# Sharing the write-back of the 16×16 lane inverses to DRAM between the SP and Activation DMA queues in the RWKV recurrence

A Trainium2 kernel in raw Bass, reviewed for correctness before it was run.

## The reference

~~~python
import math
import jax, jax.numpy as jnp
from jax import lax
import numpy as np
D_MODEL = 1024
BATCH = 1
SEQ = 256
DEPTH = 2
GRID_W = 64
CTX_LEN = 256
N_EVEN = (DEPTH + 1) // 2
N_ODD = DEPTH // 2
DN_ALPHA = (2 * DEPTH) ** 0.25
DN_BETA = (8 * DEPTH) ** -0.25
LN_EPS = 1e-6
D_FF = 2816
HY_W = D_MODEL // 2
HY_ORDER = 2
HY_IN = (HY_ORDER + 1) * HY_W
HY_EMB = 33
HY_FO = 64
HY_TARGET = 1e-2
HY_FAST = 0.3
HY_SLOW = 1.5
RW_W = D_MODEL - HY_W
RW_N = 64
RW_H = RW_W // RW_N
RW_DECAY_LORA = 64
RW_A_LORA = 64
RW_GATE_LORA = 128
RW_GN_EPS = 64e-5
RW_IN = 3 * RW_W + 2 * RW_DECAY_LORA + 2 * RW_A_LORA + RW_GATE_LORA
EV_IN = HY_IN + RW_IN
GLA_H = 4
GLA_DK = D_MODEL // 2
GLA_DV = D_MODEL
GLA_HK = GLA_DK // GLA_H
GLA_HV = GLA_DV // GLA_H
GLA_GATE_LORA = 16
GLA_NORMALIZER = 16.0
GLA_CHUNK = 64
GLA_EPS = 1e-5
OD_IN = 2 * GLA_DK + 2 * GLA_DV + 2 * GLA_GATE_LORA
kernel_name = "hyena_rwkv7_gla_prefix_trunk"
def split_sizes(z, sizes):
    idx = [sum(sizes[:i + 1]) for i in range(len(sizes) - 1)]
    return jnp.split(z, idx, axis=-1)
def layer_norm(h, g, b):
    hf = h.astype(jnp.float32)
    mu = jnp.mean(hf, -1, keepdims=True)
    var = jnp.mean(jnp.square(hf - mu), -1, keepdims=True)
    return ((hf - mu) * lax.rsqrt(var + LN_EPS)).astype(h.dtype) * g + b
def modulate(h, shift, scale):
    return h * (1 + scale) + shift
def post_norm_residual(h, y, gate, weight, g, b):
    return layer_norm(DN_ALPHA * h + weight * gate * y, g, b)
def swiglu(h, wg, wu, wd):
    return (jax.nn.silu(h @ wg) * (h @ wu)) @ wd
def neighbours(z):
    zp = jnp.pad(z, ((0, 0), (1, 1), (0, 0)))
    return zp[:, :-2], zp[:, 2:]
def conv3_centered(z, w, b):
    prev, nxt = neighbours(z)
    return prev * w[0] + z * w[1] + nxt * w[2] + b
def raster_to_columns(z):
    B, T = z.shape[:2]
    rows = T // GRID_W
    return z.reshape(B, rows, GRID_W, *z.shape[2:]).swapaxes(1, 2).reshape(z.shape)
def columns_to_raster(z):
    B, T = z.shape[:2]
    rows = T // GRID_W
    return z.reshape(B, GRID_W, rows, *z.shape[2:]).swapaxes(1, 2).reshape(z.shape)
def hyena_filters(L, w1, b1, f1, w2, b2, f2, w3):
    f32 = jnp.float32
    t = jnp.linspace(0.0, 1.0, L, dtype=f32)[:, None]
    bands = (HY_EMB - 1) // 2
    w = 2.0 * math.pi * jnp.arange(L, dtype=f32)[:, None] / L
    f = jnp.linspace(1e-4, bands - 1, bands, dtype=f32)[None, :]
    z = jnp.concatenate([t, jnp.cos(f * w), -jnp.sin(f * w)], axis=-1)
    h = jnp.sin(f1 * (z @ w1 + b1))
    h = jnp.sin(f2 * (h @ w2 + b2))
    h = (h @ w3).astype(f32).reshape(L, HY_ORDER, 2, HY_W)
    deltas = jnp.linspace(math.log(HY_TARGET) / HY_SLOW, math.log(HY_TARGET) / HY_FAST, HY_W, dtype=f32)
    window = jnp.exp(-t * jnp.abs(deltas))
    return h * window[:, None, None, :]
def bidir_long_conv(u, h_fwd, h_bwd, skip):
    L = u.shape[1]
    k = jnp.concatenate([h_fwd, jnp.zeros_like(h_fwd[:1]), h_bwd[:0:-1]], axis=0)
    uf = u.astype(jnp.float32)
    y = jnp.fft.irfft(jnp.fft.rfft(uf, n=2 * L, axis=1) * jnp.fft.rfft(k, n=2 * L, axis=0)[None],
                      n=2 * L, axis=1)[:, :L]
    return y + uf * skip
def hyena_segment(zh, conv_w, conv_b, filt, skip):
    zh = conv3_centered(zh, conv_w, conv_b)
    v, x1, x2 = jnp.split(zh, 3, axis=-1)
    y = x1.astype(jnp.float32) * bidir_long_conv(v, filt[:, 0, 0], filt[:, 0, 1], skip[0])
    y = x2.astype(jnp.float32) * bidir_long_conv(y, filt[:, 1, 0], filt[:, 1, 1], skip[1])
    return y.astype(zh.dtype)
def rwkv_prepare(zr, mu, w0, w_up, a0, a_up, g_up, k_k, k_a):
    f32 = jnp.float32
    B, T, _ = zr.shape
    prev, nxt = neighbours(zr)
    zr = zr + mu * (0.5 * (prev + nxt) - zr)
    r, k, v, wdf, wdb, adf, adb, gd = split_sizes(
        zr, [RW_W, RW_W, RW_W, RW_DECAY_LORA, RW_DECAY_LORA, RW_A_LORA, RW_A_LORA, RW_GATE_LORA])
    heads = lambda t: t.astype(f32).reshape(B, T, RW_H, RW_N)
    g = jax.nn.sigmoid(gd) @ g_up
    kk = heads(k * k_k)
    kk = kk / jnp.maximum(jnp.sqrt(jnp.sum(kk * kk, -1, keepdims=True)), 1e-12)
    dirs = []
    for d, (wd, ad) in enumerate(((wdf, adf), (wdb, adb))):
        w_log = -jax.nn.softplus(-(w0[d] + jnp.tanh(wd) @ w_up[d]).astype(f32)) - 0.5
        decay = jnp.exp(-jnp.exp(w_log))
        a = jax.nn.sigmoid((a0[d] + ad @ a_up[d]).astype(f32))
        kd = k.astype(f32) * (1 + (a - 1) * k_a)
        dirs.append((heads(decay), heads(kd), heads(a)))
    return heads(r), heads(v), kk, g, dirs
def rwkv7_scan(r, decay, k, v, kk, a, s0, reverse):
    def step(S, inp):
        r_t, w_t, k_t, v_t, kk_t, a_t = inp
        sa = jnp.einsum('bhvk,bhk->bhv', S, -kk_t)
        S = (S * w_t[:, :, None, :] + sa[..., None] * (kk_t * a_t)[:, :, None, :]
             + v_t[..., None] * k_t[:, :, None, :])
        return S, jnp.einsum('bhvk,bhk->bhv', S, r_t)
    xs = tuple(jnp.moveaxis(t, 1, 0) for t in (r, decay, k, v, kk, a))
    S, out = lax.scan(step, s0, xs, reverse=reverse)
    return jnp.moveaxis(out, 0, 1), S
def rwkv_bidir(prep, inits):
    r, v, kk, _, dirs = prep
    o_sum, k_sum, finals = 0.0, 0.0, []
    for d, ((decay, kd, a), s0) in enumerate(zip(dirs, inits)):
        o, S = rwkv7_scan(r, decay, kd, v, kk, a, s0, reverse=(d == 1))
        o_sum = o_sum + o
        k_sum = k_sum + kd
        finals.append(S)
    return o_sum, k_sum, tuple(finals)
def rwkv_readout(o, prep, k_sum, r_k, gn_g, gn_b):
    r, v, _, g, _ = prep
    B, T = o.shape[:2]
    mu = jnp.mean(o, -1, keepdims=True)
    var = jnp.mean(jnp.square(o - mu), -1, keepdims=True)
    y = ((o - mu) * lax.rsqrt(var + RW_GN_EPS)).reshape(B, T, RW_W) * gn_g + gn_b
    bonus = jnp.sum(r * k_sum * r_k, -1, keepdims=True) * v
    return (y + bonus.reshape(B, T, RW_W)) * g
def even_mixer(u_ctx, u_lat, w_in, w_out, conv_w, conv_b, f_w1, f_b1, f_freq1, f_w2, f_b2, f_freq2, f_w3,
               skip, mu, w0, w_up, a0, a_up, g_up, k_k, k_a, r_k, gn_g, gn_b, ctx_out):
    z_ctx, z_lat = u_ctx @ w_in, u_lat @ w_in
    def hyena(z):
        filt = hyena_filters(z.shape[1], f_w1, f_b1, f_freq1, f_w2, f_b2, f_freq2, f_w3)
        return hyena_segment(z[..., :HY_IN], conv_w, conv_b, filt, skip)
    p_ctx = rwkv_prepare(z_ctx[..., HY_IN:], mu, w0, w_up, a0, a_up, g_up, k_k, k_a)
    p_lat = rwkv_prepare(z_lat[..., HY_IN:], mu, w0, w_up, a0, a_up, g_up, k_k, k_a)
    s0 = jnp.zeros((z_ctx.shape[0], RW_H, RW_N, RW_N), jnp.float32)
    o_ctx, ks_ctx, fin_ctx = rwkv_bidir(p_ctx, (s0, s0))
    o_lat, ks_lat, _ = rwkv_bidir(p_lat, fin_ctx)
    y_lat = jnp.concatenate([hyena(z_lat).astype(u_lat.dtype),
                             rwkv_readout(o_lat, p_lat, ks_lat, r_k, gn_g, gn_b).astype(u_lat.dtype)], -1) @ w_out
    y_ctx = None
    if ctx_out:
        y_ctx = jnp.concatenate([hyena(z_ctx).astype(u_ctx.dtype),
                                 rwkv_readout(o_ctx, p_ctx, ks_ctx, r_k, gn_g, gn_b).astype(u_ctx.dtype)], -1) @ w_out
    return y_ctx, y_lat
def gla_prepare(z, g_up, g_b):
    f32 = jnp.float32
    B, T, _ = z.shape
    q, k, v, gdf, gdb, og = split_sizes(z, [GLA_DK, GLA_DK, GLA_DV, GLA_GATE_LORA, GLA_GATE_LORA, GLA_DV])
    logs = [(jax.nn.log_sigmoid((gd @ g_up[d] + g_b[d]).astype(f32)) / GLA_NORMALIZER).reshape(B, T, GLA_H, GLA_HK)
            for d, gd in enumerate((gdf, gdb))]
    q = q.astype(f32).reshape(B, T, GLA_H, GLA_HK) * GLA_HK ** -0.5
    k = k.astype(f32).reshape(B, T, GLA_H, GLA_HK)
    v = v.astype(f32).reshape(B, T, GLA_H, GLA_HV)
    return q, k, v, logs, og
def gla_chunked(q, k, v, g, s0):
    B, T, H, K = q.shape
    V = v.shape[-1]
    C = GLA_CHUNK
    n = T // C
    ch = lambda t: t.reshape(B, n, C, H, t.shape[-1]).transpose(0, 1, 3, 2, 4)
    q, k, v, g = ch(q), ch(k), ch(v), ch(g)
    b = jnp.cumsum(g, axis=3)
    b_ref = b[:, :, :, C // 2:C // 2 + 1]
    b_last = b[:, :, :, -1:]
    scores = jnp.einsum('bnhck,bnhsk->bnhcs', q * jnp.exp(b - b_ref), k * jnp.exp(b_ref - b))
    lower = jnp.tril(jnp.ones((C, C), bool))
    o_intra = jnp.einsum('bnhcs,bnhsv->bnhcv', jnp.where(lower, scores, 0.0), v)
    q_in = q * jnp.exp(b)
    k_out = k * jnp.exp(b_last - b)
    d_last = jnp.exp(b_last[:, :, :, 0])
    def step(S, inp):
        qc, kc, vc, dc = inp
        o = jnp.einsum('bhck,bhkv->bhcv', qc, S)
        S = S * dc[..., None] + jnp.einsum('bhck,bhcv->bhkv', kc, vc)
        return S, o
    S, o_inter = lax.scan(step, s0, tuple(jnp.moveaxis(t, 1, 0) for t in (q_in, k_out, v, d_last)))
    o = o_intra + jnp.moveaxis(o_inter, 0, 1)
    return o.transpose(0, 1, 3, 2, 4).reshape(B, T, H, V), S
def gla_bidir(q, k, v, logs, inits):
    flip = lambda t: jnp.flip(t, axis=1)
    o_f, S_f = gla_chunked(q, k, v, logs[0], inits[0])
    o_b, S_b = gla_chunked(flip(q), flip(k), flip(v), flip(logs[1]), inits[1])
    return o_f + flip(o_b), (S_f, S_b)
def gla_readout(o, og, norm_g):
    B, T = o.shape[:2]
    y = o * lax.rsqrt(jnp.mean(jnp.square(o), -1, keepdims=True) + GLA_EPS) * norm_g
    return y.reshape(B, T, GLA_DV) * jax.nn.silu(og.astype(jnp.float32))
def odd_mixer(u_ctx, u_lat, w_in, w_out, g_up, g_b, norm_g, ctx_out):
    qc, kc, vc, lc, ogc = gla_prepare(u_ctx @ w_in, g_up, g_b)
    ql, kl, vl, ll, ogl = gla_prepare(u_lat @ w_in, g_up, g_b)
    s0 = jnp.zeros((u_ctx.shape[0], GLA_H, GLA_HK, GLA_HV), jnp.float32)
    o_ctx, fin_ctx = gla_bidir(qc, kc, vc, lc, (s0, s0))
    o_lat, _ = gla_bidir(raster_to_columns(ql), raster_to_columns(kl), raster_to_columns(vl),
                         [raster_to_columns(t) for t in ll], fin_ctx)
    o_lat = columns_to_raster(o_lat)
    y_lat = gla_readout(o_lat, ogl, norm_g).astype(u_lat.dtype) @ w_out
    y_ctx = None
    if ctx_out:
        y_ctx = gla_readout(o_ctx, ogc, norm_g).astype(u_ctx.dtype) @ w_out
    return y_ctx, y_lat
def setup_inputs(seed: int = 0) -> dict:
    key = jax.random.key(seed)
    ks = iter(jax.random.split(key, 48))
    f32 = jnp.float32
    D, F, NE, NO = D_MODEL, D_FF, N_EVEN, N_ODD
    def nrm(shape, scale):
        return scale * jax.random.normal(next(ks), shape, f32)
    def near(shape, center, spread):
        return center + spread * jax.random.normal(next(ks), shape, f32)
    return {
        "x": nrm((BATCH, SEQ, D), 1.0),
        "c": nrm((BATCH, D), 1.0),
        "ctx": nrm((BATCH, CTX_LEN, D), 1.0),
        "c_ctx": nrm((D,), 1.0),
        "ada_w": nrm((DEPTH, D, 9 * D), 0.5 * D ** -0.5),
        "ada_b": nrm((DEPTH, 9 * D), 0.02),
        "ln_g": near((DEPTH, 3, D), 1.0, 0.02),
        "ln_b": nrm((DEPTH, 3, D), 0.02),
        "ffn_wg": nrm((DEPTH, 2, D, F), D ** -0.5),
        "ffn_wu": nrm((DEPTH, 2, D, F), D ** -0.5),
        "ffn_wd": nrm((DEPTH, 2, F, D), DN_BETA * F ** -0.5),
        "ev_w_in": nrm((NE, D, EV_IN), D ** -0.5),
        "ev_w_out": nrm((NE, D, D), DN_BETA * D ** -0.5),
        "hy_conv_w": nrm((NE, 3, HY_IN), 3 ** -0.5),
        "hy_conv_b": nrm((NE, HY_IN), 0.02),
        "hy_f_w1": nrm((NE, HY_EMB, HY_FO), HY_EMB ** -0.5),
        "hy_f_b1": nrm((NE, HY_FO), 0.1),
        "hy_f_freq1": near((NE, HY_FO), 1.0, 0.02),
        "hy_f_w2": nrm((NE, HY_FO, HY_FO), HY_FO ** -0.5),
        "hy_f_b2": nrm((NE, HY_FO), 0.1),
        "hy_f_freq2": near((NE, HY_FO), 1.0, 0.02),
        "hy_f_w3": nrm((NE, HY_FO, 2 * HY_ORDER * HY_W), 0.1 * HY_FO ** -0.5),
        "hy_skip": nrm((NE, HY_ORDER, HY_W), 0.5),
        "rw_mu": jax.random.uniform(next(ks), (NE, RW_IN), f32),
        "rw_w0": jax.random.uniform(next(ks), (NE, 2, RW_W), f32, -2.0, 1.0),
        "rw_w_up": nrm((NE, 2, RW_DECAY_LORA, RW_W), 0.5 * RW_DECAY_LORA ** -0.5),
        "rw_a0": nrm((NE, 2, RW_W), 0.5),
        "rw_a_up": nrm((NE, 2, RW_A_LORA, RW_W), 0.5 * RW_A_LORA ** -0.5),
        "rw_g_up": nrm((NE, RW_GATE_LORA, RW_W), RW_GATE_LORA ** -0.5),
        "rw_k_k": near((NE, RW_W), 0.85, 0.02),
        "rw_k_a": near((NE, RW_W), 1.0, 0.02),
        "rw_r_k": nrm((NE, RW_H, RW_N), 0.1),
        "rw_gn_g": near((NE, RW_W), 1.0, 0.02),
        "rw_gn_b": nrm((NE, RW_W), 0.02),
        "od_w_in": nrm((NO, D, OD_IN), D ** -0.5),
        "od_w_out": nrm((NO, GLA_DV, D), DN_BETA * GLA_DV ** -0.5),
        "gla_g_up": nrm((NO, 2, GLA_GATE_LORA, GLA_DK), GLA_GATE_LORA ** -0.5),
        "gla_g_b": nrm((NO, 2, GLA_DK), 0.5),
        "gla_norm_g": near((NO, GLA_HV), 1.0, 0.02),
    }
def reference(x, c, ctx, c_ctx, ada_w, ada_b, ln_g, ln_b, ffn_wg, ffn_wu, ffn_wd, ev_w_in, ev_w_out,
              hy_conv_w, hy_conv_b, hy_f_w1, hy_f_b1, hy_f_freq1, hy_f_w2, hy_f_b2, hy_f_freq2, hy_f_w3, hy_skip,
              rw_mu, rw_w0, rw_w_up, rw_a0, rw_a_up, rw_g_up, rw_k_k, rw_k_a, rw_r_k, rw_gn_g, rw_gn_b,
              od_w_in, od_w_out, gla_g_up, gla_g_b, gla_norm_g):
    h_lat, h_ctx = x, ctx
    s_lat = jax.nn.silu(c)[:, None, :]
    s_ctx = jax.nn.silu(c_ctx)[None, None, :]
    for l in range(DEPTH):
        last = l == DEPTH - 1
        m_lat = jnp.split(s_lat @ ada_w[l] + ada_b[l], 9, axis=-1)
        m_ctx = jnp.split(s_ctx @ ada_w[l] + ada_b[l], 9, axis=-1)
        h_lat = post_norm_residual(
            h_lat, swiglu(modulate(h_lat, m_lat[0], m_lat[1]), ffn_wg[l, 0], ffn_wu[l, 0], ffn_wd[l, 0]),
            m_lat[2], 0.5, ln_g[l, 0], ln_b[l, 0])
        h_ctx = post_norm_residual(
            h_ctx, swiglu(modulate(h_ctx, m_ctx[0], m_ctx[1]), ffn_wg[l, 0], ffn_wu[l, 0], ffn_wd[l, 0]),
            m_ctx[2], 0.5, ln_g[l, 0], ln_b[l, 0])
        u_lat = modulate(h_lat, m_lat[3], m_lat[4])
        u_ctx = modulate(h_ctx, m_ctx[3], m_ctx[4])
        if l % 2 == 0:
            e = l // 2
            y_ctx, y_lat = even_mixer(
                u_ctx, u_lat, ev_w_in[e], ev_w_out[e], hy_conv_w[e], hy_conv_b[e], hy_f_w1[e], hy_f_b1[e],
                hy_f_freq1[e], hy_f_w2[e], hy_f_b2[e], hy_f_freq2[e], hy_f_w3[e], hy_skip[e], rw_mu[e], rw_w0[e],
                rw_w_up[e], rw_a0[e], rw_a_up[e], rw_g_up[e], rw_k_k[e], rw_k_a[e], rw_r_k[e], rw_gn_g[e], rw_gn_b[e],
                ctx_out=not last)
        else:
            o = l // 2
            y_ctx, y_lat = odd_mixer(u_ctx, u_lat, od_w_in[o], od_w_out[o], gla_g_up[o], gla_g_b[o],
                                     gla_norm_g[o], ctx_out=not last)
        h_lat = post_norm_residual(h_lat, y_lat, m_lat[5], 1.0, ln_g[l, 1], ln_b[l, 1])
        h_lat = post_norm_residual(
            h_lat, swiglu(modulate(h_lat, m_lat[6], m_lat[7]), ffn_wg[l, 1], ffn_wu[l, 1], ffn_wd[l, 1]),
            m_lat[8], 0.5, ln_g[l, 2], ln_b[l, 2])
        if not last:
            h_ctx = post_norm_residual(h_ctx, y_ctx, m_ctx[5], 1.0, ln_g[l, 1], ln_b[l, 1])
            h_ctx = post_norm_residual(
                h_ctx, swiglu(modulate(h_ctx, m_ctx[6], m_ctx[7]), ffn_wg[l, 1], ffn_wu[l, 1], ffn_wd[l, 1]),
                m_ctx[8], 0.5, ln_g[l, 2], ln_b[l, 2])
    return h_lat
_drawn_inputs = setup_inputs
def setup_inputs(seed=0):
    import zlib
    import numpy as np
    out = dict(_drawn_inputs(seed))
    spreads = {}
    factors = {'ctx': 3.973,
     'c_ctx': 5.332,
     'ada_b': 5.362,
     'hy_conv_b': 36.884,
     'hy_f_b1': 6.895,
     'hy_f_freq1': 8.0,
     'hy_f_b2': 7.623,
     'hy_f_freq2': 49.105,
     'rw_w0': 3.888,
     'rw_w_up': 8.0,
     'rw_a0': 6.002,
     'rw_a_up': 7.528,
     'rw_k_k': 8.0,
     'rw_k_a': 8.0,
     'rw_r_k': 3.135,
     'rw_gn_g': 50.191,
     'rw_gn_b': 40.788,
     'gla_g_up': 4.473,
     'gla_g_b': 3.257,
     'gla_norm_g': 41.405}
    for name, (base, spread) in spreads.items():
        noise = np.random.default_rng([zlib.crc32(name.encode()), seed]).standard_normal(out[name].shape)
        drawn = base * np.exp(spread * noise) if base else spread * noise
        out[name] = __import__('jax').numpy.asarray(drawn.astype(out[name].dtype))
    for name, factor in factors.items():
        out[name] = (out[name] * factor).astype(out[name].dtype)
    return out
~~~

## The kernel before

This version passed the check below.

Parts that the change does not touch are left out, as marked.

~~~python
import math
from contextlib import ExitStack
import numpy as np
import concourse.bass as bass
from concourse import mybir
F32 = mybir.dt.float32
F32R = mybir.dt.float32r
U8 = mybir.dt.uint8
ALU = mybir.AluOpType
ACT = mybir.ActivationFunctionType
P = 128
D = 1024
KT = D // P
SEG = 256
NT = 2 * SEG
DEPTH = 2
F = 2816
FT = F // P
GRID_W = 64
ROWS = SEG // GRID_W
ALPHA = (2 * DEPTH) ** 0.25
LN_EPS = 1e-6
HW = 512
CT = HW // P
ZT = 27
HY_EMB, HY_FO = 33, 64
GN_EPS = 64e-5
GLA_EPS = 1e-5
GLA_N = 16.0
HK, HV = 128, 256
DECAY = math.exp(-0.5)
R = 2
PIECE = 1024
PIECES = 4
EVEN_PIECES = [4] * 6 + [3]
ODD_PIECES = [4, 1, 4, 4, 4, 4, 4]
FA = 12
SLOT = 4096
SUBS = 3 * DEPTH
Z_RING = 6
ARENA = 45568
LEVELS = 7
AC = 384
AN = 3 * D // AC
ADA_IN = {0: (1, 2), 2: (3, 4), 3: (5, None)}
ADA_AFTER = ((2, 3, 4, 5, 6, 7, 8, 9), (1, 2, 3, 4, 5, 6, 7, 8))
ADA_START = (40448, 0, 3072, 6144, 9216, 12288, 18688, 21760)
PAR = {}
# ... lines 49 to 63 left out
M_UP, M_LO, M_STRICT, M_GLA = 0, LEVELS, 2 * LEVELS, 2 * LEVELS + 4
LANE_LEVELS = 4
LANE = 1 << LANE_LEVELS
PE_LEVELS = LEVELS - LANE_LEVELS
SQUARE = P * P + P
# ... lines 69 to 107 left out
NMASK = 2 * LEVELS + 6
# ... lines 109 to 112 left out
TWO_PI = 2 * math.pi
PI_A = _round_bits(TWO_PI, 10)
PI_B = _round_bits(TWO_PI - PI_A, 11)
PI_C = TWO_PI - PI_A - PI_B
MAGIC = 1.5 * 2.0 ** 23
def plan():
# ... lines 119 to 129 left out
    pieces = 0
    for n, (phase, count, each) in enumerate(items):
        chunks.setdefault(phase, []).append(n)
        piece0.setdefault(phase, pieces)
# ... lines 134 to 138 left out
def program(nc, A, K, out):
    chunks, piece0, arrival, holder = plan()
    with ExitStack() as ctx:
        def sb(name, n, dt=F32, parts=P):
            return ctx.enter_context(nc.sbuf_tensor(name, [parts, n], dt))
        h_kept = nc.dram_tensor("h_kept", (P, KT * NT), F32).ap()
        strict_kept = nc.dram_tensor("strict_kept", (16 * SQUARE,), F32).ap()
        inverse_kept = nc.dram_tensor("inverse_kept", (32 * SQUARE,), F32).ap()
# ... lines 147 to 174 left out
        psum = ctx.enter_context(nc.psum_tensor("psum", [P, 8, 512], F32))
# ... lines 176 to 191 left out
        def S(name):
            if name not in sems:
                sems[name] = ctx.enter_context(nc.semaphore(name))
# ... lines 195 to 203 left out
        SPAN = 2 * (AN - 1) + 32
# ... lines 205 to 213 left out
        TOK_RING = 5
# ... lines 215 to 225 left out
        FILT_BANK = ((0, 1, 3, 4, 5), (6, 7, 3, 4, 5))
# ... lines 227 to 250 left out
        PAIRS = ((2, 3), (6, 7))
        SPARE = (2, 3, 6, 7)
        gn_sq, gn_rstd = big[:, 0:2048], big[:, 2048:4096]
        kd1_factor = arena[:, 18432:20480]
        three = lambda ap: ap.rearrange("p (c t) -> p c t", t=NT)
        zr, zk, zv = big[:, 12 * NT:16 * NT], big[:, 16 * NT:20 * NT], big[:, 20 * NT:24 * NT]
        sgw = [big[:, 0:2048], big[:, 2048:4096]]
        aa = [big[:, 4096:6144], arena[:, 20480:22528]]
        kd = [arena[:, 22528:24576], zk]
        oacc = arena[:, 40448:42496]
        state = arena[:, 42496:43008].rearrange("p (d c v) -> p d c v", d=2, c=CT)
        gate, kk = arena[:, 22528:24576], arena[:, 16384:18432]
        ar = arena[:, 0:4096].rearrange("p (b d c a t) -> p b d c a t", b=2, d=2, c=CT, a=2)
        bk0 = [at.rearrange("p (d c t) -> p d c t", d=2, c=CT) for at in (arena[:, 18432:19456], h[:, 2048:3072])]
        bk1 = arena[:, 19456:20480].rearrange("p (d c t) -> p d c t", d=2, c=CT)
        bkt = arena[:, 4096:6144].rearrange("p (d a c) -> p d a c", d=2, a=2)
        nm = arena[:, 6144:9216].rearrange("p (d h a t) -> p d h a t", d=2, h=4, a=3)
        nm_of = arena[:, 6144:9216].rearrange("p (d c e a t) -> p d c e a t", d=2, c=2, e=2, a=3)
        def taken(groups):
            return 2 * groups + 2 * min(groups, 6)
        def chunk_of(d, j):
            return j if d == 0 else j ^ 1
        def strict_by_half(gi):
            if gi % 4 == 2:
                flat = big[:, chunk_of(0, 0) * P:chunk_of(0, 0) * P + 1]
                apart = 4 * NT + (chunk_of(1, 0) - chunk_of(0, 0)) * P
                return bass.AP(tensor=flat.tensor, offset=flat.offset,
                               ap=[flat.ap[0], [apart, 2], [2 * NT, 2], [NT, 2], [1, P]])
            home = h[:, gi // 2 % 2 * 1024:(gi // 2 % 2 + 1) * 1024] if gi % 2 else arena[:, 9216:10240]
            return home.rearrange("p (d c e t) -> p d c e t", d=2, c=2, e=2)
        def strict_bank(gi):
            return 2 if gi in (2, 3) or (gi > 3 and gi % 2 == 0) else 0
        def strict_of(gi, d, hh):
            return strict_by_half(gi)[:, d, hh // 2, hh % 2]
        lane_n, lane_v, lane_p = h[:, 3072:3328], h[:, 3328:3584], h[:, 3584:4096]
        def square_rows(kept, first_, n):
            return kept[first_ * SQUARE:(first_ + n) * SQUARE].rearrange("(q x) -> q x", q=n)[:, 0:P * P]\
                .rearrange("q (p t) -> p q t", t=P)
        def square_blocks(kept, first_, n):
            v_ = kept[first_ * SQUARE:(first_ + n) * SQUARE].rearrange("(l x) -> l x", l=8 * n)
            return v_[:, 0:LANE * P].rearrange("l (r t) -> l r t", t=P)[:, :, 0:LANE]
        def lane_block(ap, m, row, col, order):
            step = {"q": 2 * m * (LANE + 1), "r": LANE, "c": 1, "-": 0}
            flat = ap[:, row * LANE + col:row * LANE + col + 1]
            count = {"q": LANE // (2 * m)}
            return bass.AP(tensor=flat.tensor, offset=flat.offset,
                           ap=[flat.ap[0]] + [[step[o], count.get(o, m)] for o in order])
        tu_homes = (arena[:, 10240:12288], arena[:, 43008:45056])
        tus = [at.rearrange("p (k d h t) -> p d k h t", k=2, d=2, h=4)
               for at in tu_homes]
        zs = arena[:, 12288:13312].rearrange("p (d h t) -> p d h t", d=2, h=4)
        xs = arena[:, 13312:14336].rearrange("p (d a h v) -> p d a h v", d=2, a=2, h=4)
        vt = arena[:, 14336:16384].rearrange("p (b c) -> p b c", b=4)
        decays = [[at.rearrange("p (c t) -> p c t", c=CT) for at in (arena[:, 38912:39424], arena[:, 39424:39936],
                                                                      rs[:, 0:512])],
                  [at.rearrange("p (c t) -> p c t", c=CT) for at in (tmp[:, 0:512], tmp[:, 512:1024],
                                                                      arena[:, 45056:45568])]]
        half = small[:, 64:96].rearrange("p (d c n) -> p d c n", d=2, c=CT)
        edec = small[:, 96:128].rearrange("p (d c n) -> p d c n", d=2, c=CT)
        carry = small[:, 32:64].rearrange("p (d c n) -> p d c n", d=2, c=CT)
        g_up_late = zk[:, 0:512]
        w_out_first = big[:, 4096:4096 + SLOT]
        def blocks(ap, m, which):
            lead = " ".join("abc"[:len(ap.shape) - 2])
            return ap.rearrange(f"p {lead} (g s m) -> p {lead} g s m", s=2, m=m)[(slice(None),) * (len(ap.shape)) + (which,)]
        def packed(ap, m):
            return ap.rearrange("p (g m) -> p g m", m=m)
        gq = big[:, 0:1024].rearrange("p (c t) -> p c t", c=4)
        gk = big[:, 1024:3072].rearrange("p (c t) -> p c t", c=4)
        gvt = big[:, 3072:7168].rearrange("p (b c) -> p b c", b=4)
        gog = big[:, 7168:9216].rearrange("p (c t) -> p c t", c=8)
        ggd = big[0:32, 9216:9728]
        lga = [big[:, 9728:11776], big[:, 11776:13824]]
        lgb = [arena[:, 24576:26624], arena[:, 41984:44032]]
        gcs = [at.rearrange("p (c t) -> p c t", c=4) for at in lga]
        gg = [at.rearrange("p (c t) -> p c t", c=4) for at in lgb]
        quarter = lambda ap: ap.rearrange("p (c t) -> p c t", c=4)
        kout = [quarter(lgb[0][:, 0:1024]), quarter(arena[:, 44032:45056])]
        kh = [quarter(lgb[0][:, 1024:2048]), quarter(lga[0][:, 0:1024])]
        qh = [quarter(lga[0][:, 1024:2048]), quarter(lgb[1][:, 0:1024])]
        pair_of = lambda ap: ap.rearrange("p (b c) -> p b c", b=2)
        kot = [pair_of(big[:, 0:1024]), pair_of(lgb[1][:, 1024:2048])]
        kht = [pair_of(lgb[0][:, 0:1024]), pair_of(arena[:, 44032:45056])]
# ... lines 334 to 340 left out
        TURNS = [(len(OD_TILES) + n) % 8 for n in range(8)]
# ... lines 342 to 368 left out
        XCHUNK = lambda d, n: n if d == 0 else 3 - n
        def segments(g):
            return (0, 1) if g < 4 else (1,)
        U_BASE = [KT * (g + (g > 1) + (g > 4)) for g in range(SUBS)]
        FFN = (0, 2, 3, 5)
        LAST = 4
# ... lines 375 to 411 left out
        def _(sp):
# ... lines 413 to 421 left out
            def load_up(phase, g, c0, c):
# ... lines 423 to 425 left out
                free(n)
                for a_, w in enumerate((A["ffn_wg"], A["ffn_wu"])):
                    sp.dma_start(dst[:, a_], w[l, i].rearrange("(k p) f -> p k f", p=P)
                                 [:, :, (c0 + c) * 256:(c0 + c + 1) * 256]).then_inc(S(f"slot{n % R}"), 16)
# ... lines 430 to 436 left out
            def load_cols(phase, g, w, blocks_, c0=0, home=None):
                v = w.rearrange("(k p) n -> p k n", p=P)
                for c, (at, m) in enumerate(blocks_, c0):
                    n = chunks[phase, g][c]
                    free(n)
# ... lines 442 to 482 left out
                ada(gb, 6)
                down_b(0)
                ada(gb, 7)
                down_b(1)
                down_b(2)
            def take_back(gi):
                if gi >= 2:
                    sp.wait_ge(S("sa_mm"), 2 * (gi - 1))
                dst = tu_homes[gi % 2].rearrange("p (q t) -> p q t", t=P)
                src = square_rows(inverse_kept, 16 * (gi % 2), 16)
                for at in (slice(0, 64), slice(64, P)) if gi >= 2 else (slice(0, P),):
                    sp.dma_start(dst[at, :, at], src[at, :, at]).then_inc(S(f"tu_in{gi % 2}"), 16)
            def inverse_blocks():
                sp.wait_ge(S("h_ready"), 2 * KT)
                sp.dma_start(h_kept, h[:, :]).then_inc(S("h_moves"), 16)
                sp.wait_ge(S("nm_zero"), 2)
                for i in range(2):
                    sp.dma_start(square_rows(inverse_kept, 16 * i, 16), h[:, 0:2048].rearrange("p (q t) -> p q t", t=P))\
                        .then_inc(S("h_moves"), 16)
                sp.wait_ge(S("h_moves"), 48)
                def keep_strict(j):
                    for gi in (2 * j, 2 * j + 1):
                        sp.wait_ge(S("a_done"), 2 * gi + 2)
                        if gi % 2:
                            sp.dma_start(square_rows(strict_kept, 8, 8),
                                         strict_by_half(gi).rearrange("p d c e t -> p (d c e) t")).then_inc(S("lane_moves"), 16)
                        else:
                            for d in range(2):
                                sp.dma_start(square_rows(strict_kept, 4 * d, 4),
                                             strict_by_half(gi)[:, d].rearrange("p c e t -> p (c e) t"))\
                                    .then_inc(S("lane_moves"), 16)
                keep_strict(0)
                for j in range(4):
                    sp.wait_ge(S("lane_moves"), 144 * j + 48)
                    for dst in (lane_n, lane_p[:, 0:256]):
                        sp.dma_start(dst.rearrange("l (r c) -> l r c", c=LANE), square_blocks(strict_kept, 0, 16))\
                            .then_inc(S("lane_moves"), 16)
                    sp.wait_ge(S("lanes"), j + 1)
                    for hf in range(2):
                        if j:
                            sp.wait_ge(S(f"tu_in{hf}"), 32 * j - 16)
                        for k, src in enumerate((lane_v, lane_p[:, 0:256])):
                            sp.dma_start(square_blocks(inverse_kept, 16 * hf + 8 * k, 8),
                                         src[64 * hf:64 * hf + 64].rearrange("l (r c) -> l r c", c=LANE))\
                                .then_inc(S("lane_moves"), 16)
                        if j == 0 and hf:
                            keep_strict(1)
                        sp.wait_ge(S("lane_moves"), 144 * j + (192 if j == 0 and hf else 112 + 32 * hf))
                        if 2 * j + hf < 7:
                            take_back(2 * j + hf)
                    if 0 < j < 3:
                        keep_strict(j + 1)
            EVEN = [(512 * c, min(512, ZT * P - 512 * c)) for c in range(7)]
            ODD = [(512, 512), (2048, 128), (0, 512), (1024, 512), (1536, 512), (2080, 512), (2592, 512)]
            def load_filter(name, dst, src):
                sp.dma_start(dst, src).then_inc(S(name), 16)
            load_filter("ld_mlp", zT, K["k_zT"])
            load_filter("ld_mlp", fw1, A["hy_f_w1"][0])
            for i, name in enumerate(("hy_f_b1", "hy_f_freq1", "hy_f_b2", "hy_f_freq2")):
                load_filter("ld_mlp", hyp[0:HY_FO, i:i + 1], A[name].rearrange("e n -> n e"))
            load_filter("ld_mlp", fw2, A["hy_f_w2"][0])
            load_ada(0, 0)
            load_filter("ld_filt", w3, A["hy_f_w3"][0])
            load_filter("ld_filt", big[:, 6656:7680], K["k_win"])
            load_filter("ld_filt", skip_row, A["hy_skip"].rearrange("e o c -> e o c"))
            load_filter("ld_filt", arena[:, 44544:45568], K["k_dft"])
            load_filter("ld_filt", arena[:, 43520:43776], K["k_sin0"])
            for c in range(1, 6):
                load_ada(0, c)
            sp.wait_ge(S("ada_used"), 3)
            load_up("up_a", 0, 0, 0)
            load_ada(0, 6)
            load_ada(0, 7)
            sp.wait_ge(S("ada_used"), 4)
            for g in range(SUBS):
                if g == 1:
                    load_cols("even_in", g, A["ev_w_in"][0], EVEN)
                    inverse_blocks()
                    sp.wait_ge(S("slots_b"), 12)
                    sp.dma_start(g_up_late, A["rw_g_up"][0]).then_inc(S("ld_lora"), 16)
                    take_back(7)
                    sp.wait_ge(S("slots_a"), 14)
                    load_cols("even_out", g, A["ev_w_out"][0], [(0, 512)], home=w_out_first)
                    sp.wait_ge(S("z_mm"), 2 * PE_LEVELS * 8)
                    sp.wait_ge(S("r_mm"), 24)
                    sp.wait_ge(S("bk_turned"), 16)
# ... lines 569 to 574 left out
                else:
                    load_ffn(g, 1 if g == 0 else 0)
            for n, (q, b) in enumerate(((0, 0), (0, 1), (1, 0))):
                sp.wait_ge(S("rows_out"), (1, 2, 4)[n])
                for r in range(ROWS):
# ... lines 580 to 583 left out
        def _(act):
# ... lines 585 to 672 left out
            def ffn_silu(g):
                f = FFN.index(g)
                TN = NT if g < 5 else SEG
# ... lines 676 to 718 left out
            def even_mixer():
# ... lines 720 to 774 left out
                def decays_of(j, d, from_, to):
# ... lines 776 to 788 left out
                    else:
                        steps = [(recv, cs, DECAY), (key[:, :, 1:P], cs[:, :, 0:P - 1], -DECAY),
                                 (key[:, :, 0:1], hf_, DECAY), (read[:, :, 1:P], cs[:, :, 0:P - 1], DECAY),
                                 (read[:, :, 0:1], hf_, -DECAY)]
                    for i, (dst, src, scale) in list(enumerate(steps))[from_:to]:
                        ins = act.activation(dst, src, ACT.Exp, scale=scale)
                        if i == len(steps) - 1:
# ... lines 796 to 799 left out
                v_out(2)
                v_out(3)
                act.wait_ge(S("hy_i"), 4)
                decays_of(0, 1, 0, 5)
                act.wait_ge(S("hy_done"), 4)
                act.activation(aa[0], a_first, ACT.Copy).then_inc(S("rates"), 1)
                def z_out(gi, lv):
                    m = 1 << lv
                    for d in range(2):
                        act.wait_ge(S("z_mm"), 2 * (PE_LEVELS * gi + lv - LANE_LEVELS) + d + 1)
                        act.activation(blocks(zs[:, d].rearrange("p h t -> p (h t)"), m, d),
                                       blocks(bank[d], m, d), ACT.Copy).then_inc(S("zs"), 1)
                def right_side_out(gi):
                    act.wait_ge(S("x_mm"), gi + 1)
                    for e in range(2):
                        dst = xs[:, :, 0].rearrange("p d (c e) v -> p e d c v", e=2)[:, e]
                        act.activation(dst, bank[6 + e][:, 0:256].rearrange("p (d c v) -> p d c v", d=2, c=2), ACT.Copy)\
                           .then_inc(S("xs"), 1)
                def keys_out(j, d):
                    for q in range(2):
                        act.wait_ge(S("bk_turned"), 4 * j + 2 * (1 - d) + q + 1)
                        act.activation(bkt[:, d, q], bank[4 * d + q], ACT.Copy).then_inc(S("bkt"), 1)
                def state_out(gi):
                    for d in range(2):
                        act.wait_ge(S("o_add"), taken(gi) + 2 * d + 1)
                        for c in (2 * (gi % 2), 2 * (gi % 2) + 1):
                            ins = act.activation(state[:, d, c], state[:, d, c], ACT.Copy,
                                                 scale=carry[:, d, c, gi // 2:gi // 2 + 1])
                    ins.then_inc(S("state_new"), 1)
                decays_of(1, 0, 0, 5)
                decays_of(1, 1, 0, 5)
                for gi in range(8):
                    j, hf = gi // 2, gi % 2
                    z_out(gi, 4)
                    if hf == 0 and 0 < j < 3:
                        decays_of(j + 1, 0, 0, 5)
                    if gi:
                        right_side_out(gi - 1)
                    if hf == 0 and 0 < j < 3:
                        decays_of(j + 1, 1, 0, 5)
                    z_out(gi, 5)
                    if gi == 6:
                        act.wait_ge(S("slots_a"), 14)
                        for k in range(CT):
                            out_hi(1, yhy[:, k], k, NT)
                    z_out(gi, 6)
                    if hf == 0:
                        keys_out(j, 1)
                        keys_out(j, 0)
                    if 0 < gi < 7:
                        state_out(gi - 1)
                    if gi == 7:
                        for c in range(CT):
                            act.wait_ge(S("lora_psum"), 16 + c + 1)
                            act.activation(gate[:, c * NT:(c + 1) * NT], bank[2 + c % 2], ACT.Copy)\
                               .then_inc(S("lora_out"), 1)
                right_side_out(7)
                act.wait_ge(S("os_mm"), 16)
                for q in range(3):
                    hi("even_out", 1, q)
                for i in range(4):
                    at = slice(i * NT, (i + 1) * NT)
                    act.wait_ge(S("gn_centred"), i + 1)
                    act.activation(gn_sq[:, at], oacc[:, at], ACT.Square).then_inc(S("gn_sq"), 1)
                hi("even_out", 1, 3)
                for i in range(4):
                    act.wait_ge(S("gn_var"), i + 1)
                    act.activation(gn_rstd[:, i * NT:(i + 1) * NT], bank[4 + i], ACT.Ln, scale=1 / 64.0,
                                   bias=eps[:, 2:3]).then_inc(S("mix_ln"), 1)
                for i in range(4):
                    at = slice(i * NT, (i + 1) * NT)
                    act.wait_ge(S("mix_ln"), i + 1)
                    act.activation(gn_rstd[:, at], gn_rstd[:, at], ACT.Exp, scale=-0.5).then_inc(S("gn_rstd"), 1)
                for k in range(CT, KT):
                    act.wait_ge(S("mixed"), k - CT + 1)
                    out_hi(1, three(oacc)[:, k - CT], k, NT)
                for q in range(PIECES, KT):
                    hi("even_out", 1, q)
            def odd_mixer():
                act.wait_ge(S("gup_zero"), 1)
                load("ld_gla", gup[0:16, 0, :], A["gla_g_up"][0, 0])
                load("ld_gla", gup[16:32, 1, :], A["gla_g_up"][0, 1])
                load("ld_gla", greset, K["k_reset"])
                for i, (q, kind, j) in enumerate(OD_TILES):
                    act.wait_ge(S("z1_psum"), i + 1)
                    for piece in range(OD_PIECES):
# ... lines 886 to 901 left out
                    ins.then_inc(S("z1_done"), 1)
                    for d, at in enumerate(LG_EXP):
                        if (kind, j) == at:
                            act.wait_ge(S("z1_done"), i + 1)
                            act.activation(lga[d], lga[d], ACT.Exp, scale=-1.0).then_inc(S("lg_exp"), 1)
                    for d, at in enumerate(LG_LN):
                        if (kind, j) == at:
                            act.wait_ge(S("lg_exp"), d + 1)
                            act.activation(lga[d], lga[d], ACT.Ln, bias=eps[:, 3:4]).then_inc(S("lg_ln"), 1)
                    for d, at in enumerate(LG_FACTORS):
                        if (kind, j) == at:
                            fl = lambda x: x.rearrange("p c t -> p (c t)")
# ... lines 914 to 918 left out
                            act.activation(fl(kh[d]), fl(kh[d]), ACT.Exp, scale=-sign / GLA_N).then_inc(S("lat_exp"), 1)
                for n, q in enumerate(TURNS):
                    act.wait_ge(S("ko_turned"), n + 1)
                    dst = kot[n // 2][:, n % 2] if n < 4 else kht[(n - 4) // 2][:, n % 2]
# ... lines 923 to 972 left out
        def _(pe):
# ... lines 974 to 978 left out
            pe.wait_ge(S("ld_par"), 16 * 18)
            for i, n in enumerate((120, 120, 125)):
                ins = pe.transpose(bank[0][:, i * P:i * P + n], stage[i][0:n, :], ident[0:n, 0:n])
            ins.then_inc(S("par_turned"), 1)
# ... lines 983 to 1133 left out
            def norm(g):
                TN = NT if g < 4 else SEG
# ... lines 1136 to 1161 left out
            def even_mixer():
# ... lines 1163 to 1261 left out
                def strict(gi):
# ... lines 1263 to 1273 left out
                    for d in range(2):
                        for cc in range(2):
                            for e, hp in enumerate(half_rows):
                                ins = mm(bank[strict_bank(gi) + e][:, (2 * d + cc) * P:(2 * d + cc + 1) * P],
                                         bk0[j % 2][hp, d, 2 * hf + cc], ar[hp, j % 2, d, 2 * hf + cc, 0], True, True)
                    ins.then_inc(S("a_mm"), 1)
                def rest(gi, r):
# ... lines 1281 to 1292 left out
                    for cc in range(2):
                        c = 2 * hf + cc
                        if r:
                            d = r - 1
                            for e, hp in enumerate(half_rows):
                                ins = mm(bank[6 + e][:, cc * 2 * P:(cc + 1) * 2 * P], bk1[hp, d, c],
                                         ar[hp, j % 2, d, c].rearrange("p a t -> p (a t)"), True, True)
                        else:
                            for d in range(2):
                                for e, hp in enumerate(half_rows):
                                    ins = mm(bank[6 + e][:, (2 * d + cc) * P:(2 * d + cc + 1) * P], bk0[j % 2][hp, d, c],
                                             ar[hp, j % 2, d, c, 1], True, True)
# ... lines 1305 to 1320 left out
                def right_side(gi):
# ... lines 1322 to 1325 left out
                    for d in range(2):
                        for cc in range(2):
                            c = 2 * hf + cc
                            dst = [bank[6 + e][:, (2 * d + cc) * 64:(2 * d + cc + 1) * 64] for e in range(2)]
                            for e, hp in enumerate(half_rows):
                                mm(dst[e], ar[hp, j % 2, d, c, 0], state[hp, d, c], True, False)
                            for e in range(2):
# ... lines 1333 to 1343 left out
                def outputs(gi):
# ... lines 1345 to 1347 left out
                    for d in range(2):
                        pe.wait_ge(S("sa"), 2 * gi + d + 1)
                        for cc in range(2):
                            c = 2 * hf + cc
                            heads = [(2 * cc + e, hp, bank[6 + d][hp]) for e, hp in enumerate(half_rows)]
                            v = [vt[:, chunk_of(d, j), vcol(gi, hh)] for hh, _, _ in heads]
                            out_ = [b[:, cc * P:(cc + 1) * P] for _, _, b in heads]
                            new = [b[:, 2 * P + cc * 64:2 * P + (cc + 1) * 64] for _, _, b in heads]
                            for e, (hh, _, _) in enumerate(heads):
                                mm(out_[e], xs[:, d, 1, hh], nm[:, d, hh, 0], True, False)
                            for e, (hh, _, _) in enumerate(heads):
                                mm(out_[e], v[e], nm[:, d, hh, 2], False, False)
                            for e, (_, hp, _) in enumerate(heads):
                                ins = mm(out_[e], state[hp, d, c], ar[hp, j % 2, d, c, 1], False, True)
                            if j < 3:
                                for e, (hh, _, _) in enumerate(heads):
                                    mm(new[e], bkt[:, d, 0, vcol(gi, hh)], xs[:, d, 1, hh], True, False)
                                for e, (hh, _, _) in enumerate(heads):
                                    ins = mm(new[e], bkt[:, d, 1, vcol(gi, hh)], v[e], False, True)
                        ins.then_inc(S("os_mm"), 1)
# ... lines 1368 to 1372 left out
                def widen_z(gi, lv):
                    tu = tus[gi % 2]
                    if lv == LANE_LEVELS:
                        pe.wait_ge(S(f"tu_in{gi % 2}"), 32 * (gi // 2) + 16)
                        if gi == 0:
                            pe.wait_ge(S("a_done"), 4)
# ... lines 1379 to 1453 left out
            def odd_mixer():
                first_pair(4, "odd_in", bank[0:2], slice(0, NT), ("z1_psum", "z1_psum"))
                for i, (q, kind, j) in enumerate(OD_TILES):
                    if i < 2:
                        continue
# ... lines 1459 to 1485 left out
                pe.wait_ge(S("lat_in"), 1)
                for n, q in enumerate(TURNS):
                    pe.wait_ge(S("z1_done"), len(OD_TILES) - 7 + n)
                    keys, at = (kout[n // 2], n % 2) if n < 4 else (kh[(n - 4) // 2], n % 2)
# ... lines 1490 to 1564 left out
        def _(ve):
            v = Count()
            for i, val in enumerate((LN_EPS / ALPHA ** 2, GLA_EPS, GN_EPS, 1.0)):
                ve.memset(eps[:, i:i + 1], val).then_inc(S("ve_steps"), v.step())
            ve.wait_ge(S("ve_steps"), v.n)
# ... lines 1570 to 1586 left out
            ve.wait_ge(S("par_turned"), 1)
            for i, n in enumerate((120, 120, 125)):
                ve.tensor_copy(par[:, i * P:i * P + n], bank[0][:, i * P:i * P + n]).then_inc(S("ve_steps"), v.step())
            ve.wait_ge(S("ve_steps"), v.n)
# ... lines 1591 to 1665 left out
            def ffn_gate(g):
                f = FFN.index(g)
                TN = NT if g < 5 else SEG
# ... lines 1669 to 1770 left out
            def even_mixer():
# ... lines 1772 to 1934 left out
                def take_outputs(gi):
                    j, hf = gi // 2, gi % 2
                    for d in range(2):
# ... lines 1938 to 1946 left out
                        else:
                            ve.tensor_tensor(dst, dst, src, ALU.add).then_inc(S("o_add"), 1)
                turned = lambda ap: ap.rearrange("p (r c) -> p c r", c=LANE)
                def lane_steps(m):
                    def sums(out_, m):
                        q = LANE // (2 * m)
                        ve.wait_ge(S("ve_steps"), v.n)
                        ve.tensor_reduce(out_, lane_p[:, 0:q * m ** 3].rearrange("p (q i j k) -> p q i j k", q=q, i=m, j=m),
                                         mybir.AxisListType.X, ALU.add).then_inc(S("ve_steps"), v.step())
                        ve.wait_ge(S("ve_steps"), v.n)
                    def products(m, left, right):
                        n = m ** 3
                        for q in range(LANE // (2 * m)):
                            at = 2 * m * q
                            ve.tensor_tensor(lane_p[:, q * n:(q + 1) * n].rearrange("p (i j k) -> p i j k", i=m, j=m),
                                             lane_block(left[0], m, at + left[1], at + left[2], "r-c"),
                                             lane_block(right[0], m, at + right[1], at + right[2], "-cr"), ALU.mult)                                .then_inc(S("ve_steps"), v.step())
                    return sums, products
                def lane_left(m):
                    sums, products = lane_steps(m)
                    products(m, (lane_n, 0, m), (lane_v, m, m))
                    sums(lane_block(lane_n, m, 0, 0, "qrc"), m)
                def lane_right(m):
                    sums, products = lane_steps(m)
                    products(m, (lane_v, 0, 0), (lane_n, 0, 0))
                    sums(lane_block(lane_v, m, 0, m, "qrc"), m)
                def lane_level(m):
                    lane_left(m)
                    lane_right(m)
                def lane_pairs(j):
                    def pairs():
                        b_ = lambda ap, row, col_, order: lane_block(ap, 2, row, col_, order)
                        p_ = lane_p[:, 0:8].rearrange("p (q r) -> p q r", r=2)
                        ve.tensor_tensor(p_, b_(lane_n, 0, 2, "qr"), b_(lane_v, 2, 3, "q-"), ALU.mult)                            .then_inc(S("ve_steps"), v.step())
                        ve.wait_ge(S("ve_steps"), v.n)
                        ve.tensor_tensor(b_(lane_n, 0, 3, "qr"), b_(lane_n, 0, 3, "qr"), p_, ALU.add)                            .then_inc(S("ve_steps"), v.step())
                        ve.wait_ge(S("ve_steps"), v.n)
                        ve.tensor_tensor(p_, b_(lane_n, 1, 2, "qc"), b_(lane_v, 0, 1, "q-"), ALU.mult)                            .then_inc(S("ve_steps"), v.step())
                        ve.wait_ge(S("ve_steps"), v.n)
                        ve.tensor_tensor(b_(lane_v, 0, 2, "qc"), b_(lane_n, 0, 2, "qc"), p_, ALU.add)                            .then_inc(S("ve_steps"), v.step())
                        ve.tensor_copy(b_(lane_v, 1, 2, "qc"), b_(lane_n, 1, 2, "qc")).then_inc(S("ve_steps"), v.step())
                        ve.wait_ge(S("ve_steps"), v.n)
                    ve.wait_ge(S("lane_moves"), 144 * j + 80)
                    for at in (32, 96):
                        ve.tensor_copy(lane_n[at:at + 32].rearrange("p (r c) -> p r c", c=LANE), turned(lane_p[at:at + 32, 0:256]))\
                            .then_inc(S("ve_steps"), v.step())
                    ve.wait_ge(S("ve_steps"), v.n)
                    ve.tensor_copy(lane_block(lane_v, 1, 0, 1, "q"), lane_block(lane_n, 1, 0, 1, "q"))\
                        .then_inc(S("ve_steps"), v.step())
                    ve.wait_ge(S("ve_steps"), v.n)
                    pairs()
                def lanes_out():
                    ve.tensor_copy(lane_p[:, 0:256].rearrange("p (r c) -> p r c", c=LANE), turned(lane_v))\
                        .then_inc(S("lanes"), 1)
                lane_pairs(0)
                lane_level(4)
# ... lines 2003 to 2057 left out
            def odd_mixer():
                for i, (q, kind, j) in enumerate(OD_TILES):
                    if kind == "lg":
                        ve.wait_ge(S("z1_psum"), i + 1)
# ... lines 2062 to 2147 left out
            for g in range(SUBS):
# ... lines 2149 to 2157 left out
                norm(g)
            for n, (q, b) in enumerate(((0, 0), (0, 1), (1, 0))):
                ve.wait_ge(S("out_turned"), n + 1)
                ve.tensor_copy(o_out[:, b, q], bank[2 * b + q]).then_inc(S("rows_out"), 1)
        @block.gpsimd
        def _(pool):
# ... lines 2164 to 2191 left out
            def recurrence_slots():
                p = Count()
                pool.wait_ge(S("h_moves"), 16)
                pool.memset(h[:, 0:2048], 0.0).then_inc(S("nm_zero"), 1)
                pool.memset(lane_v, 0.0).then_inc(S("pool_steps"), p.step())
                pool.wait_ge(S("pool_steps"), p.n)
                pool.memset(lane_v[:, 0:LANE * LANE:LANE + 1], 1.0).then_inc(S("nm_zero"), 1)
                pool.wait_ge(S("kd_f"), 4)
                tile_of = lambda ap, c: ap[:, c * NT:(c + 1) * NT]
# ... lines 2201 to 2227 left out
                for j in range(3):
# ... lines 2229 to 2232 left out
                    else:
                        pool.wait_ge(S("rates"), 1)
                        pool.wait_ge(S("lanes"), 1)
                    for d in range(2):
                        pool.wait_ge(S("exped"), 2 * (j + 1) + d + 1)
# ... lines 2238 to 2273 left out
OD_TILES = ([(j, "k", j) for j in range(4)] + [(4, "gd", 0)]
            + [at for j in range(4) for at in ((5 + j, "q", j), (None, "lg", 2 * j), (None, "lg", 2 * j + 1))]
            + [(9 + 2 * (j // 4), "v", j) for j in range(16)] + [(17 + j, "og", j) for j in range(8)])
LG_EXP, LG_LN = (("lg", 3), ("lg", 7)), (("q", 2), ("v", 0))
LG_FACTORS = (("v", 7), ("v", 15))
OD_PIECES = 25
def kernel(**inputs):
# ... lines 2281 to 2284 left out
    for name, value in inputs.items():
        arr = np.ascontiguousarray(value)
        arrays["in_" + name] = arr
        A[name] = nc.dram_tensor("in_" + name, arr.shape, mybir.dt.from_np(arr.dtype), kind="ExternalInput").ap()
    for name, arr in constants().items():
        arrays[name] = arr
        K[name] = nc.dram_tensor(name, arr.shape, mybir.dt.from_np(arr.dtype), kind="ExternalInput").ap()
    out = nc.dram_tensor("out", (1, SEG, D), F32, kind="ExternalOutput").ap()
# ... lines 2293 to 2296 left out
~~~

## The change

After each round of lane inversions, four DMAs scatter the small inverse blocks from `lane_v` and `lane_p` into `inverse_kept`, and SP then reads them back as full squares. The change issues the `lane_p` half of those DMAs from the Activation queue in rounds 1 to 3, so that issue time is split over two queues. A helper, `lanes_home`, holds the shared DMA. Activation issues its pair after the second widening level of each odd group, under the same `lanes` and `tu_in` conditions that SP uses.

~~~diff
--- before.py
+++ after.py
@@ -288,8 +288,12 @@
                 .rearrange("q (p t) -> p q t", t=P)
         def square_blocks(kept, first_, n):
             v_ = kept[first_ * SQUARE:(first_ + n) * SQUARE].rearrange("(l x) -> l x", l=8 * n)
             return v_[:, 0:LANE * P].rearrange("l (r t) -> l r t", t=P)[:, :, 0:LANE]
+        def lanes_home(queue, hf, k):
+            src = (lane_v, lane_p[:, 0:256])[k][64 * hf:64 * hf + 64]
+            queue.dma_start(square_blocks(inverse_kept, 16 * hf + 8 * k, 8), src.rearrange("l (r c) -> l r c", c=LANE))\
+                .then_inc(S("lane_moves"), 16)
         def lane_block(ap, m, row, col, order):
             step = {"q": 2 * m * (LANE + 1), "r": LANE, "c": 1, "-": 0}
             flat = ap[:, row * LANE + col:row * LANE + col + 1]
             count = {"q": LANE // (2 * m)}
@@ -520,12 +524,10 @@
                     sp.wait_ge(S("lanes"), j + 1)
                     for hf in range(2):
                         if j:
                             sp.wait_ge(S(f"tu_in{hf}"), 32 * j - 16)
-                        for k, src in enumerate((lane_v, lane_p[:, 0:256])):
-                            sp.dma_start(square_blocks(inverse_kept, 16 * hf + 8 * k, 8),
-                                         src[64 * hf:64 * hf + 64].rearrange("l (r c) -> l r c", c=LANE))\
-                                .then_inc(S("lane_moves"), 16)
+                        for k in range(1 if j else 2):
+                            lanes_home(sp, hf, k)
                         if j == 0 and hf:
                             keep_strict(1)
                         sp.wait_ge(S("lane_moves"), 144 * j + (192 if j == 0 and hf else 112 + 32 * hf))
                         if 2 * j + hf < 7:
@@ -837,8 +839,13 @@
                         right_side_out(gi - 1)
                     if hf == 0 and 0 < j < 3:
                         decays_of(j + 1, 1, 0, 5)
                     z_out(gi, 5)
+                    if hf and j < 3:
+                        act.wait_ge(S("lanes"), j + 2)
+                        for at in range(2):
+                            act.wait_ge(S(f"tu_in{at}"), 32 * j + 16)
+                            lanes_home(act, at, 1)
                     if gi == 6:
                         act.wait_ge(S("slots_a"), 14)
                         for k in range(CT):
                             out_hi(1, yhy[:, k], k, NT)
~~~

## The check

The check is the build for the chip, then a run in the instruction-level simulator with its race detector on. The run must end, and the outputs must be finite and agree with the reference within bounds. The ways it can end:

A. it passes
B. a data race: two accesses to the same memory (SBUF, PSUM or DRAM) that nothing orders, a PSUM bank conflict among them
C. a semaphore race: a wait that different increments can meet, or an increment or clear that is not ordered with a wait and can change what the wait sees
D. deadlock or hang: instructions wait on each other for ever, whether the build finds the cycle, the simulator stops, or the run times out
E. NaN or inf turns up in an output or on the way
F. wrong values: finite, but they differ from the reference by more than the check allows
G. a read of memory that was never written or still holds another tile's data, or an access out of bounds
H. the build refuses the kernel: no space, an operand or instruction that the hardware rules do not allow, or a check of the builder such as low-precision accumulation
I. the chip stops the program with an error

## The review, before the run

**Indices and layout.** `lanes_home(queue, hf, k)` builds the same source slice (64 partitions) and the same `square_blocks(inverse_kept, 16 * hf + 8 * k, 8)` destination (64 rows) as the removed loop. Round 0 keeps all four DMAs on SP. Activation's `hf and j < 3` gives j = 0, 1, 2, which serve SP rounds J = j+1 = 1, 2, 3. No DMA is lost or doubled.

**Sources `lane_v` and `lane_p`.** VectorE writes them and signals `lanes`. Activation waits `lanes >= j + 2`, which is J+1, the same value as SP's. For J < 3 the next overwrite of `lane_p` is SP's load after `lane_moves >= 144 * (J+1) + 48`, and that of `lane_v` is VectorE's in `lane_pairs`, after `144 * (J+1) + 80`. Both values need every DMA of round J, Activation's included, so reuse is safe.

**Destination `inverse_kept`, write after read.** `take_back` adds 16 to `tu_in` for gi < 2 and 32 afterwards. Activation waits `32 * j + 16`, which is 32J−16 and matches SP: 16, 48, 80. The previous read of each half is complete before it is overwritten.

**`lane_moves` totals.** `keep_strict` contributes 48, the two loads 32 and the four write-backs 64, so 144 per round. The totals are unchanged, and the wait `144 * j + 48` still needs everything. VectorE's wait at `144 * j + 80` is also exact, because no write-back can start until `lanes` advances.

**`lane_moves` inside a round.** This is the place that deserves the least trust. Before the change, SP issued the two hf=0 writes and waited `144 * j + 112`. Nothing else could be in flight on the semaphore, so 112 meant exactly those two.

Now take J = 1, where the base after the loads is 224. SP issues (hf 0, k 0) and waits for 256. Activation issues (0, 1) and then, with no wait on the first write or on SP, (1, 1).

Its only gate for the second DMA is `tu_in1 >= 16`. That was met by `take_back(1)` in round 0, so it holds nothing back. Three +16 completions can therefore arrive while SP waits for two.

The value 256 can be reached by (0,0)+(0,1), by (0,0)+(1,1), or by (0,1)+(1,1). The Trainium skill's DMA page gives the same warning for DMAs in flight that share a semaphore: a count can be filled by the other transfer's engine completions. Two DMAs of one queue are not ordered in completion either.

After that wait SP runs `take_back(2)`, which reads squares 0–15 of `inverse_kept`. Squares 8–15 come from (0, 1), and the wait does not prove that write has landed. Likely completion order may make the values right in a particular run, but it is not an ordering. The same holds for J = 2 (waits 400) and J = 3 (waits 544).

The hf=1 wait at `144 * j + 144` requires all four and is exact. The ambiguity is confined to hf=0. A separate semaphore per half would close it. So would making Activation's second DMA wait for `tu_in0` from this round.

**Deadlock.** SP now depends on Activation reaching the point after `z_out(gi, 5)` for odd gi. That needs `take_back` of the same gi, issued a round earlier. Activation in turn waits for VectorE's next `lanes`. If VectorE emitted `lanes_out` behind work that needs `z_out(gi, 6)`, there would be a cycle. Those VectorE lines are left out, so a small chance remains.

**Other classes.** There is no new PSUM use, no new uninitialised region, no dtype change and no arithmetic change. DMA from the Activation queue is already used by this kernel (`load` in `odd_mixer`).

The unsafe read could also be reported as a DRAM data race. The ambiguous wait comes before that read, so the semaphore fault should be met first.

Chances: A 8%, B 10%, C 71%, D 8%, E 0.5%, F 1%, G 0.5%, H 0.5%, I 0.5%.

Forecast: C

## The result

The version failed with a semaphore race.

~~~text
SemaphoreRace: SP (I-204) waits for semaphore $119 lane_moves >= 256, which can be met by SP (I-202) (incremented it to 240), Activation (I-1222) (incremented it to 256) and also by Activation (I-1222) (incremented it to 256), Activation (I-1224) (incremented it to 272): on hardware the wait may pass after either.
~~~

## The repair

A later version passed the same check. Against the failing version:

~~~diff
--- before.py
+++ after.py
@@ -519,19 +519,19 @@
                 for j in range(4):
                     sp.wait_ge(S("lane_moves"), 144 * j + 48)
                     for dst in (lane_n, lane_p[:, 0:256]):
                         sp.dma_start(dst.rearrange("l (r c) -> l r c", c=LANE), square_blocks(strict_kept, 0, 16))\
                             .then_inc(S("lane_moves"), 16)
                     sp.wait_ge(S("lanes"), j + 1)
                     for hf in range(2):
                         if j:
                             sp.wait_ge(S(f"tu_in{hf}"), 32 * j - 16)
-                        for k in range(1 if j else 2):
+                        for k in range(1 if j and hf == 0 else 2):
                             lanes_home(sp, hf, k)
                         if j == 0 and hf:
                             keep_strict(1)
                         sp.wait_ge(S("lane_moves"), 144 * j + (192 if j == 0 and hf else 112 + 32 * hf))
                         if 2 * j + hf < 7:
                             take_back(2 * j + hf)
                     if 0 < j < 3:
                         keep_strict(j + 1)
             EVEN = [(512 * c, min(512, ZT * P - 512 * c)) for c in range(7)]
@@ -836,21 +836,20 @@
                     if hf == 0 and 0 < j < 3:
                         decays_of(j + 1, 0, 0, 5)
                     if gi:
                         right_side_out(gi - 1)
                     if hf == 0 and 0 < j < 3:
                         decays_of(j + 1, 1, 0, 5)
                     z_out(gi, 5)
                     if hf and j < 3:
                         act.wait_ge(S("lanes"), j + 2)
-                        for at in range(2):
-                            act.wait_ge(S(f"tu_in{at}"), 32 * j + 16)
-                            lanes_home(act, at, 1)
+                        act.wait_ge(S("tu_in0"), 32 * j + 16)
+                        lanes_home(act, 0, 1)
                     if gi == 6:
                         act.wait_ge(S("slots_a"), 14)
                         for k in range(CT):
                             out_hi(1, yhy[:, k], k, NT)
                     z_out(gi, 6)
                     if hf == 0:
                         keys_out(j, 1)
                         keys_out(j, 0)
                     if 0 < gi < 7:
~~~

## Which parts matter

Each of these was run through the same check:

- only the part of the repair at lines 528 to 528 (from `for k in range(1 if j else 2):`) of the failing version: failed with a semaphore race, as before
- only the part of the repair at lines 845 to 847 (from `for at in range(2):`) of the failing version: deadlocked ("DeadlockException: Deadlock detected! / simulate(): machine quiescent with 23 timeline(s) still parked — deadlock: /   core 0 I-1276: parked on SemWait { wait: SyncWait { sync_type: semaphore, id: 127, ant_name: Some("z_mm"), wait_mode: sem_ge_imm, wait_value: Some(19), wait_reg: None }, receive_overhead_ns: 8 }")

## Why

**The fault.** SP's wait for the first half of a round counts completions on `lane_moves`, and the change lets a third DMA count towards it. In rounds j = 1 to 3 SP now issues one write-back per half, from `for k in range(1 if j else 2):`. Activation issues the other two back to back, in `for at in range(2):`.

**The arithmetic.** Each round adds 144: 48 from `keep_strict`, 32 from the two lane loads and 64 from the four write-backs. In round 1 the count stands at 144 + 80 = 224 once the loads are in. At `hf = 0` SP waits for `144 * j + 112` = 256, which is two write-backs. 256 is that expression at j = 1 only.

The two write-backs it means are (hf 0, k 0) from SP and (hf 0, k 1) from Activation. Activation goes on to (hf 1, k 1). Between the two it waits only for `tu_in1 >= 32 * j + 16`, with Activation's own j = 0, so 16. That is the completion of `take_back(1)`, issued in round 0. Nothing makes Activation wait for SP's write or for SP's wait.

So three increments of 16 can be in flight while SP waits for two. The tool prints two sets that reach 256. One is SP's I-202 with Activation's I-1222. The other is Activation's I-1222 with I-1224, and leaves SP's own write out.

After the wait SP runs `take_back(2)`, which reads squares 0–15 of `inverse_kept`. SP's write fills squares 0–7 and Activation's first fills 8–15. Under the printed second set, squares 0–7 may still hold the previous round's inverses. `take_back(2)` also waits on `sa_mm`, but that says nothing about whether these writes have landed.

**The repair.** It moves (hf 1, k 1) back to SP, with `for k in range(1 if j and hf == 0 else 2):`. On Activation the `lanes` wait, the `tu_in0` wait and `lanes_home(act, 0, 1)` remain. SP issues both second-half writes after its 256 wait has passed, so only two increments can bring the count from 224 to 256. This is a cure and not a silencing: passing the wait now proves that both first-half writes have landed. The wait values themselves are unchanged. Activation's `tu_in1` wait goes with the DMA it guarded, and SP still has its own `tu_in{hf}` wait.

**What the part runs show.** The two halves of the repair are one move and need each other.

- Line 528 alone leaves Activation's second write in place, and the semaphore race stays.
- Lines 845–847 alone remove that write without a replacement. In round 1 only three write-backs are issued, so the count stops at 272, while SP's `hf = 1` wait needs 288. That SP wait comes before `take_back(3)` in SP's code. PE's `widen_z` for gi = 3 waits for `tu_in1 >= 48`, which `take_back(3)` would supply. The parked wait `z_mm >= 19` equals `z_out`'s formula at gi = 3, lv = 4, d = 0. So the waiter on `z_mm` waits for PE, and PE waits for SP's read-back, which sits behind a count that can no longer be reached.

The `lanes_home` helper, its slices and the per-round total of 144 have nothing to do with the fault. The repair keeps them.

**Not settled.** The tool stopped at 256. By the same arithmetic the waits at 400 and 544, in rounds 2 and 3, had the same fault, but no run shows it. The parked-wait message does not name the engine, so naming it rests on the formula. Whether the failing version's numbers would have been wrong was not run.

## On a chip

It can do harm on a chip: SP could start `take_back` before one of the first-half writes has landed and load the previous round's blocks, which would give wrong values without an error. The code shows that nothing holds the third DMA back until SP's wait has passed, and the Trainium skill's page on DMA reports stale data read on trn2 when two DMAs in flight shared one semaphore. No run of this kernel on a chip is shown, so how often it would happen is open.

## The review in hindsight

The review was right, and named the wait and value the tool reported. The deciding step was to ask which DMAs could be in flight during each `lane_moves` wait, and not only whether the totals still matched. It found that "Three +16 completions can therefore arrive while SP waits for two", because `tu_in1 >= 16` "was met by `take_back(1)` in round 0, so it holds nothing back".

Its judgement that the `hf=1` wait is exact fits the repair, which leaves that wait as it was. Its remaining worry about a deadlock over `lanes` is answered for the repaired version, which keeps Activation's `lanes` wait and passes.

One small difference: it worked out the harm for squares 8–15, with (0, 1) missing. The tool's printed second set leaves out SP's own (0, 0), which is squares 0–7. The review's list of three sets contains that case. Its two suggested cures, a semaphore per half or a `tu_in0` wait from this round before Activation's second DMA, were not run.

## What to carry to other kernels

When a DMA moves to another queue but keeps its semaphore, recheck every intermediate wait on that semaphore, not only the per-round total. For each wait, list the increments that can be in flight at that moment: if more can arrive than the wait needs, and nothing orders the extra ones behind the counted ones, the count does not say which writes have landed. A guard already satisfied by an earlier round does not hold a later DMA back. When a DMA is moved back, add it on one engine and remove it on the other together, because half of that move here left either the race or a count that could not be reached.
